# A change to a kernel

A Trainium2 kernel in Tile for eight cores. Each change is traced through the code before it is run; then its result is given, and at the end why.

## The reference

~~~python
import math
import jax, jax.numpy as jnp
from jax import lax
import numpy as np
D_MODEL = 2048
BATCH = 1
SEQ = 512
DEPTH = 1
N_META = 16
BLOCK_Q = 128
SB_HEADS = 8
SB_HEAD_DIM = 128
SB_WIDTH = SB_HEADS * SB_HEAD_DIM
DIFF_HEADS = 8
DIFF_QK_DIM = 64
DIFF_V_DIM = 2 * DIFF_QK_DIM
DIFF_QK_WIDTH = DIFF_HEADS * 2 * DIFF_QK_DIM
DIFF_WIDTH = DIFF_HEADS * DIFF_V_DIM
MIX_WIDTH = SB_WIDTH + DIFF_WIDTH
IN_SIZES = (SB_WIDTH, SB_WIDTH, SB_WIDTH, SB_WIDTH,
            DIFF_QK_WIDTH, DIFF_QK_WIDTH, DIFF_WIDTH, DIFF_WIDTH)
IN_WIDTH = 4 * SB_WIDTH + 2 * DIFF_QK_WIDTH + 2 * DIFF_WIDTH
ROPE_THETA = 500000.0
ROT_DIM = DIFF_QK_DIM // 4
RMS_EPS = 1e-6
SUBLN_EPS = 1e-5
kernel_name = "hybrid_stickbreak_diffattn_layer"
def rms_norm(x, w, eps=RMS_EPS):
    xf = x.astype(jnp.float32)
    y = xf * lax.rsqrt(jnp.mean(xf * xf, axis=-1, keepdims=True) + eps)
    return (y * w.astype(jnp.float32)).astype(x.dtype)
def lambda_init_for(layer):
    return 0.8 - 0.6 * math.exp(-0.3 * layer)
def partial_rope(x, cos, sin):
    half = ROT_DIM // 2
    c = cos[None, :, None, None, :]
    s = sin[None, :, None, None, :]
    x1 = x[..., :half]
    x2 = x[..., half:ROT_DIM]
    return jnp.concatenate([x1 * c - x2 * s, x2 * c + x1 * s, x[..., ROT_DIM:]], axis=-1)
def stick_breaking_block(q, k, v, q_pos, k_pos):
    z = jnp.einsum('bhqd,bhkd->bhqk', q, k) / math.sqrt(q.shape[-1])
    mask = k_pos[None, :] < q_pos[:, None]
    log_beta = jax.nn.log_sigmoid(z)
    log_keep = jnp.where(mask, jax.nn.log_sigmoid(-z), 0.0)
    tail = lax.cumsum(log_keep, axis=3, reverse=True) - log_keep
    a = jnp.where(mask, jnp.exp(log_beta + tail), 0.0)
    return jnp.einsum('bhqk,bhkd->bhqd', a, v)
def diff_attention_block(q, k, v, lam, q_pos, k_pos):
    s = jnp.einsum('bhcqd,bhckd->bhcqk', q, k) / math.sqrt(q.shape[-1])
    mask = k_pos[None, :] <= q_pos[:, None]
    p = jax.nn.softmax(jnp.where(mask, s, -jnp.inf), axis=-1)
    w = p[:, :, 0] - lam * p[:, :, 1]
    return jnp.einsum('bhqk,bhkd->bhqd', w, v)
def setup_float32(seed: int = 0) -> dict:
    key = jax.random.key(0)
    ks = jax.random.split(key, 13)
    f32 = jnp.float32
    x = jax.random.normal(ks[0], (BATCH, SEQ, D_MODEL), f32)
    meta = jax.random.normal(ks[1], (N_META, D_MODEL), f32)
    norm_w = 1.0 + 0.02 * jax.random.normal(ks[2], (DEPTH, D_MODEL), f32)
    w_in = jax.random.normal(ks[3], (DEPTH, D_MODEL, IN_WIDTH), f32) * D_MODEL ** -0.5
    q_norm_w = 1.0 + 0.02 * jax.random.normal(ks[4], (DEPTH, DIFF_QK_DIM), f32)
    k_norm_w = 1.0 + 0.02 * jax.random.normal(ks[5], (DEPTH, DIFF_QK_DIM), f32)
    lambda_q1 = 0.1 * jax.random.normal(ks[6], (DEPTH, DIFF_QK_DIM), f32)
    lambda_k1 = 0.1 * jax.random.normal(ks[7], (DEPTH, DIFF_QK_DIM), f32)
    lambda_q2 = 0.1 * jax.random.normal(ks[8], (DEPTH, DIFF_QK_DIM), f32)
    lambda_k2 = 0.1 * jax.random.normal(ks[9], (DEPTH, DIFF_QK_DIM), f32)
    subln_w = 1.0 + 0.02 * jax.random.normal(ks[10], (DEPTH, DIFF_V_DIM), f32)
    w_out = jax.random.normal(ks[11], (DEPTH, MIX_WIDTH, D_MODEL), f32) * MIX_WIDTH ** -0.5
    return {"x": x, "meta": meta, "norm_w": norm_w, "w_in": w_in,
            "q_norm_w": q_norm_w, "k_norm_w": k_norm_w,
            "lambda_q1": lambda_q1, "lambda_k1": lambda_k1,
            "lambda_q2": lambda_q2, "lambda_k2": lambda_k2,
            "subln_w": subln_w, "w_out": w_out}
def reference_float32(x, meta, norm_w, w_in, q_norm_w, k_norm_w, lambda_q1, lambda_k1,
              lambda_q2, lambda_k2, subln_w, w_out):
    f32 = jnp.float32
    b, seq = x.shape[0], x.shape[1]
    h = jnp.concatenate(
        [jnp.broadcast_to(meta[None].astype(x.dtype), (b, N_META, D_MODEL)), x], axis=1)
    t_all = h.shape[1]
    pos = jnp.arange(t_all, dtype=f32)
    inv_freq = ROPE_THETA ** (-jnp.arange(0, ROT_DIM, 2, dtype=f32) / ROT_DIM)
    ang = pos[:, None] * inv_freq[None, :]
    cos, sin = jnp.cos(ang), jnp.sin(ang)
    split_at = list(np.cumsum(IN_SIZES)[:-1])
    real_blocks = [(N_META + i * BLOCK_Q, N_META + (i + 1) * BLOCK_Q)
                   for i in range(seq // BLOCK_Q)]
    for l in range(DEPTH):
        last = l == DEPTH - 1
        q_start = N_META if last else 0
        blocks = ([] if last else [(0, N_META)]) + real_blocks
        lam_init = lambda_init_for(l)
        u = rms_norm(h, norm_w[l])
        proj = jnp.einsum('btd,de->bte', u, w_in[l])
        sb_q, sb_k, sb_v, sb_g, df_q, df_k, df_v, df_g = jnp.split(proj, split_at, axis=-1)
        def heads(t, n, d):
            return t.reshape(b, t.shape[1], n, d).transpose(0, 2, 1, 3).astype(f32)
        sbq = heads(sb_q[:, q_start:], SB_HEADS, SB_HEAD_DIM)
        sbk = heads(sb_k, SB_HEADS, SB_HEAD_DIM)
        sbv = heads(sb_v, SB_HEADS, SB_HEAD_DIM)
        dq = df_q.reshape(b, t_all, DIFF_HEADS, 2, DIFF_QK_DIM).astype(f32)
        dk = df_k.reshape(b, t_all, DIFF_HEADS, 2, DIFF_QK_DIM).astype(f32)
        dq = partial_rope(rms_norm(dq, q_norm_w[l]), cos, sin).transpose(0, 2, 3, 1, 4)
        dk = partial_rope(rms_norm(dk, k_norm_w[l]), cos, sin).transpose(0, 2, 3, 1, 4)
        dq = dq[:, :, :, q_start:]
        dv = heads(df_v, DIFF_HEADS, DIFF_V_DIM)
        lam = (jnp.exp(jnp.sum(lambda_q1[l].astype(f32) * lambda_k1[l].astype(f32)))
               - jnp.exp(jnp.sum(lambda_q2[l].astype(f32) * lambda_k2[l].astype(f32)))
               + lam_init)
        sb_outs, df_outs = [], []
        for (a, e) in blocks:
            q_pos = jnp.arange(a, e)
            k_pos = jnp.arange(e)
            qa, qe = a - q_start, e - q_start
            sb_outs.append(stick_breaking_block(
                sbq[:, :, qa:qe], sbk[:, :, :e], sbv[:, :, :e], q_pos, k_pos))
            df_outs.append(diff_attention_block(
                dq[:, :, :, qa:qe], dk[:, :, :, :e], dv[:, :, :e], lam, q_pos, k_pos))
        t_q = t_all - q_start
        sb_o = jnp.concatenate(sb_outs, axis=2).transpose(0, 2, 1, 3).reshape(b, t_q, SB_WIDTH)
        df_o = jnp.concatenate(df_outs, axis=2).transpose(0, 2, 1, 3)
        df_o = (rms_norm(df_o, subln_w[l], SUBLN_EPS) * (1.0 - lam_init)).reshape(b, t_q, DIFF_WIDTH)
        mixed = jnp.concatenate(
            [sb_o * jax.nn.silu(sb_g[:, q_start:].astype(f32)),
             df_o * jax.nn.silu(df_g[:, q_start:].astype(f32))], axis=-1).astype(h.dtype)
        y = jnp.einsum('bte,ed->btd', mixed, w_out[l])
        h = jnp.concatenate([h[:, :q_start], h[:, q_start:] + y], axis=1)
    return h[:, N_META:]
_drawn_inputs = setup_float32
def setup_float32(seed=0):
    import zlib
    import numpy as np
    out = dict(_drawn_inputs(seed))
    spreads = {}
    factors = {'norm_w': 3.761,
     'q_norm_w': 8.0,
     'k_norm_w': 8.0,
     'lambda_q1': 6.971,
     'lambda_k2': 8.0,
     'subln_w': 22.897}
    for name, (base, spread) in spreads.items():
        noise = np.random.default_rng([zlib.crc32(name.encode()), seed]).standard_normal(out[name].shape)
        drawn = base * np.exp(spread * noise) if base else spread * noise
        out[name] = __import__('jax').numpy.asarray(drawn.astype(out[name].dtype))
    for name, factor in factors.items():
        out[name] = (out[name] * factor).astype(out[name].dtype)
    return out
def setup_inputs():
    return {k: jnp.asarray(v).astype(jnp.bfloat16) for k, v in setup_float32(0).items()}
def reference(**inputs):
    out = reference_float32(**{k: v.astype(jnp.float32) for k, v in inputs.items()})
    return jax.tree.map(lambda v: v.astype(jnp.bfloat16), out)
~~~

## The kernel

This version passes the check below.

~~~python
import math
import ml_dtypes
import numpy as np
from concourse import mybir
import concourse.bass as bass
from concourse.libnrt import PhysicalAddress, logical_to_physical_core_id, get_dma_mask_from_physical
AF = mybir.ActivationFunctionType
ALU = mybir.AluOpType
AX = mybir.AxisListType
BF = mybir.dt.bfloat16
FH = mybir.dt.float16
F32 = mybir.dt.float32
def input_shard_spec():
    eight = ("core_a", "core_b", "hbm")
    return {"w_out": (None, None, eight), "x": (None, None, eight), "meta": (None, eight), "norm_w": (None, eight)}
def _consts():
    pos = np.arange(528, dtype=np.float64)
    inv = 500000.0 ** (-np.arange(0, 16, 2, dtype=np.float64) / 16)
    ang = pos[:, None] * inv[None, :]
    c, s = np.cos(ang), np.sin(ang)
    row = np.concatenate([c, c, -s, s], axis=1)
    tab = np.zeros((128, 5, 32), np.float32)
    for b in range(4):
        tab[:, b] = row[16 + 128 * b:16 + 128 * (b + 1)]
    tab[112:, 4] = row[:16]
    ident = np.eye(128, dtype=np.float32)
    q = np.arange(128)[:, None]
    k = np.arange(128)[None, :]
    m_sb = np.where(k < q, 0.0, -1e30).astype(np.float32)
    m_df = np.where(k <= q, 0.0, -1e30).astype(np.float32)
    cst = np.concatenate([ident, m_sb, m_df], axis=1)
    return tab.reshape(128, 160), cst.astype(ml_dtypes.bfloat16)
def kernel(tc, ins, outs):
    nc = tc.nc
    x, meta, w, wo, out = ins["x"], ins["meta"], ins["w_in"], ins["w_out"], outs[0]
    tab_np, cst_np = _consts()
    tab_d = nc.inline_tensor(tab_np)
    cst_d = nc.inline_tensor(cst_np)
    lam_init = 0.8 - 0.6 * math.exp(0.0)
    SEGS = [(4, 5), (0, 1), (2, 6), (3, 7)]
    with tc.sbuf_pool(name="sbuf", bufs=1) as pool, tc.sbuf_pool(name="work", bufs=2) as wk, \
            tc.psum_pool(name="pst", bufs=2) as pst, tc.psum_pool(name="psa", bufs=3) as psa, \
            tc.psum_pool(name="pss", bufs=1) as pss, tc.psum_pool(name="psm", bufs=1) as psm:
        pid = nc.sync.partition_id()
        xs = pool.tile([128, 4, 256], BF, name="xs")
        wt = pool.tile([128, 16, 8, 128], BF, name="wt")
        mt = pool.tile([128, 256], BF, name="mt")
        cst = pool.tile([128, 384], BF, name="cst")
        ident, m_sb, m_df = (cst[:, i * 128:(i + 1) * 128] for i in range(3))
        idh = pool.tile([128, 128], FH, name="idh")
        tab = pool.tile([128, 5, 2, 16], F32, name="tab")
        nwb = pool.tile([128, 2], BF, name="nwb")
        wq = pool.tile([128, 2, 64], BF, name="wq")
        lv = pool.tile([128, 4, 64], BF, name="lv")
        sub = pool.tile([128, 1], BF, name="sub")
        subc = pool.tile([128, 1], F32, name="subc")
        Ss = [pool.tile([128, 17 + 128 * (b + 1)], F32, name=f"S{b}") for b in range(4)]
        wot = pool.tile([128, 16, 256], BF, name="wot")
        xv = x[0].rearrange("(b p) d -> p b d", p=128)
        wv = w[0].rearrange("(k p) (s c) -> p k s c", p=128, s=8)
        nc.sync.dma_start(out=xs[:], in_=xv)
        nc.scalar.dma_start(out=cst[:, 0:128], in_=cst_d[:, 0:128])
        nc.scalar.dma_start(out=nwb[:], in_=ins["norm_w"][0].rearrange("(j p) -> p j", p=128))
        nc.vector.memset(mt[:], 0.0)
        nc.scalar.dma_start(out=mt[112:128, :], in_=meta[:, :])
        def load_w(p, j):
            for g in SEGS[p]:
                nc.sync.dma_start(out=wt[:, j::2, g, :], in_=wv[:, j::2, g, bass.ds(pid * 128, 128)])
        def hold_w(p, j):
            for g in SEGS[p]:
                nc.gpsimd.memset(wt[0:1, j, g, 0:1], 0.0)
        mhalf = pool.tile([128, 8], F32, name="mhalf")
        one = pool.tile([128, 1], F32, name="one")
        half = pool.tile([128, 1], F32, name="half")
        nwT = pool.tile([128, 2], F32, name="nwT")
        xTm = pool.tile([128, 8, 32], FH, name="xTm")
        xm = [[pool.tile([128, 256], FH, name=f"xm{j}{h}") for h in range(2)] for j in range(2)]
        xmm = pool.tile([128, 2, 16], FH, name="xmm")
        xTp = [[pool.tile([128, 8, 256], FH, name=f"xTp{j}{h}") for h in range(2)] for j in range(2)]
        ssp = pool.tile([128, 5], F32, name="ssp")
        ssa = pool.tile([128, 8, 5], F32, name="ssa")
        mraw = pool.tile([128, 4, 128], FH, name="mraw")
        aws = [pool.tile([128, 240 + 128 * b + 16], BF, name=f"aw{b}") for b in range(4)]
        wws = [pool.tile([128, 240 + 128 * b + 16], BF, name=f"ww{b}") for b in range(4)]
        yall = [pool.tile([128, 8, 256], BF, name=f"yall{b}") for b in range(4)]
        qk = [pool.tile([128, 5, 128], FH, name=f"qk{b}") for b in range(5)]
        qkS = [pool.tile([128, 2, 128], FH, name=f"qkS{b}") for b in range(5)]
        qkD = [pool.tile([128, 3, 128], FH, name=f"qkD{b}") for b in range(5)]
        raw = [pool.tile([128, 256], FH, name=f"raw{b}") for b in range(5)]
        rw = [pool.tile([128, 256], FH, name=f"rw{b}") for b in range(5)]
        wqk = pool.tile([128, 4, 64], BF, name="wqk")
        m4 = pool.tile([128, 8], F32, name="m4")
        m4e = pool.tile([128, 8], F32, name="m4e")
        vv = [pool.tile([128, 2, 128], BF, name=f"vv{b}") for b in range(5)]
        gss = [pool.tile([128, 4], F32, name=f"gss{b}") for b in range(5)]
        gse = [pool.tile([128, 4], F32, name=f"gse{b}") for b in range(5)]
        rst = [pool.tile([128, 4], F32, name=f"rst{b}") for b in range(5)]
        rr = pool.tile([128, 8], F32, name="rr")
        ms = pool.tile([128, 8], F32, name="ms")
        sst = pool.tile([128, 5], F32, name="sst")
        hr = pool.tile([128, 4], F32, name="hr")
        ls = pool.tile([128, 2], F32, name="ls")
        le = pool.tile([128, 2], F32, name="le")
        nlam = pool.tile([128, 1], F32, name="nlam")
        mps = psm.tile([128, 2, 16], F32, name="mps")
        acc1 = [psa.tile([128, 2, 256], F32, name="acc") for _ in range(2)]
        def wseg(k, p):
            a, b = SEGS[p]
            return wt[:, k, a:b + 1:(b - a), :]
        def xk(k, b):
            return xTp[k % 2][b // 2][:, k // 2, (b % 2) * 128:(b % 2 + 1) * 128]
        def xmk(k):
            return xTm[:, k // 2, (k % 2) * 16:(k % 2 + 1) * 16]
        ET = mybir.EngineType
        load_w(0, 0)
        with tc.collective(replica_groups=[list(range(8))],
                           shared_outs=[t[:] for tt in xTp for t in tt] + [xTm[:], ssa[:]], sems=6) as cc, \
                tc.manual_schedule(engines={ET.PE, ET.Activation, ET.DVE, ET.Pool, ET.SP}):
            xsem = cc.sems
            def gather(i, dst, src):
                cc.remote_dma_broadcast_einops(dst, src, remote_sem=xsem[i], repeat="R p f -> S p R f")
                cc.wait_inc(xsem[i], 16, acquire=[dst])
            nc.scalar.preload_act_table_set("exp_and_others")
            nc.vector.tensor_copy(nwT[:], nwb[:])
            for j in range(2):
                for h in range(2):
                    tp = pst.tile([128, 256], BF, name="tp")
                    for b in range(2):
                        nc.tensor.transpose(tp[:, b * 128:(b + 1) * 128], xs[:, 2 * h + b, j * 128:(j + 1) * 128], ident)
                    nc.vector.tensor_scalar_mul(xm[j][h][:], tp[:], nwT[:, j:j + 1])
            gather(0, xTp[0][0][:], xm[0][0][:])
            gather(1, xTp[0][1][:], xm[0][1][:])
            for b in range(4):
                jk = wk.tile([128, 256], BF, name="junka")
                nc.scalar.activation(jk[:], xs[:, b, :], AF.Square, accum_out=ssp[:, b:b + 1])
            jk = wk.tile([128, 256], BF, name="junka")
            nc.scalar.activation(jk[:], mt[:], AF.Square, accum_out=ssp[:, 4:5])
            tp = pst.tile([128, 2, 128], BF, name="tp")
            for j in range(2):
                nc.tensor.transpose(tp[:, j, :], mt[:, j * 128:(j + 1) * 128], ident)
            nc.vector.tensor_mul(xmm[:], tp[:, :, 112:128], nwT[:].unsqueeze(2).broadcast_to([128, 2, 16]))
            hold_w(0, 1)
            nc.gpsimd.memset(mraw[:], 0.0)
            for b in range(4):
                nc.gpsimd.memset(qk[b][:, 2, 0:64], 0.0)
                nc.gpsimd.memset(qk[b][:, 4, 64:128], 0.0)
            for tl in aws + wws:
                nc.gpsimd.memset(tl[:, 0:112], 0.0)
            for b in range(4):
                nc.gpsimd.memset(Ss[b][:, 16 + 128 * (b + 1):17 + 128 * (b + 1)], 1.0)
            gather(2, xTp[1][0][:], xm[1][0][:])
            gather(3, xTp[1][1][:], xm[1][1][:])
            hold_w(1, 0)
            gather(4, ssa[:], ssp[:])
            gather(5, xTm[:], xmm[:].rearrange("p j t -> p (j t)"))
            load_w(0, 1)
            load_w(1, 0)
            nc.sync.dma_start(out=wq[:, 0, :], in_=ins["q_norm_w"][0].partition_broadcast(128))
            nc.sync.dma_start(out=wq[:, 1, :], in_=ins["k_norm_w"][0].partition_broadcast(128))
            nc.sync.dma_start(out=tab[:].rearrange("p a b c -> p (a b c)"), in_=tab_d[:, :])
            load_w(1, 1)
            nc.sync.dma_start(out=cst[:, 128:384], in_=cst_d[:, 128:384])
            load_w(2, 0)
            for i, n in enumerate(["lambda_q1", "lambda_k1", "lambda_q2", "lambda_k2"]):
                nc.sync.dma_start(out=lv[:, i, :], in_=ins[n][0].partition_broadcast(128))
            nc.sync.dma_start(out=sub[:], in_=ins["subln_w"].rearrange("o p -> p o"))
            load_w(2, 1)
            load_w(3, 0)
            load_w(3, 1)
            nc.sync.dma_start(out=wot[:], in_=wo[0].rearrange("(t p) c -> p t c", p=128))
            for t_, v_ in ((mhalf, -0.5), (one, 1.0), (half, 0.5), (ms, 1.0)):
                nc.vector.memset(t_[:], v_)
            nc.vector.tensor_copy(idh[:], ident)
            nc.vector.tensor_reduce(sst[:], ssa[:].rearrange("p r c -> p c r"), AX.X, ALU.add)
            nc.vector.tensor_scalar(ms[:, 0:5], sst[:], 1.0 / 2048, 1e-6, ALU.mult, ALU.add)
            nc.gpsimd.tensor_tensor(rr[:, 0:5], ms[:, 0:5], mhalf[:, 0:5], ALU.pow)
            nc.vector.tensor_scalar_mul(m4[:], ms[:], 4.0 / 128)
            nc.vector.tensor_scalar_mul(m4e[:], ms[:], 4e-5)
            for tl in yall:
                nc.gpsimd.memset(tl[:], 0.0)
            for j in range(2):
                for h in range(2):
                    for k in range(j, 16, 2):
                        for b in (2 * h, 2 * h + 1):
                            nc.tensor.matmul(acc1[h][:, b % 2, :], xk(k, b), wseg(k, 0),
                                             start=(k == 0 and b % 2 == 0), stop=(k == 15), skip_group_check=True)
                for k in range(j, 16, 2):
                    nc.tensor.matmul(mps[:, 0, :], wt[:, k, 5, :], xmk(k), start=(k == 0), stop=(k == 15),
                                     skip_group_check=True)
            nc.vector.tensor_copy(mraw[:, 1, 112:128], mps[:, 0, :])
        acc = {}
        def proj(key, p, b, k0, k1):
            if k0 == 0:
                acc[key] = psa.tile([128, 256], F32, name="acc")
            for k in range(k0, k1):
                nc.tensor.matmul(acc[key][:], xk(k, b), wseg(k, p),
                                 start=(k == 0), stop=(k == 15))
        def rope(v, b, n):
            t1 = wk.tile([128, n, 16], F32, name="t1")
            t2 = wk.tile([128, n, 2, 8], F32, name="t2")
            cb = tab[:, b, 0:1, :].broadcast_to([128, n, 16])
            sbt = tab[:, b, 1:2, :].broadcast_to([128, n, 16])
            nc.vector.tensor_mul(t1[:], v, cb)
            nc.vector.tensor_mul(t2[:], v.rearrange("p n (h e) -> p n h e", h=2)[:, :, ::-1, :],
                                 sbt.rearrange("p n (h e) -> p n h e", h=2))
            nc.vector.tensor_add(v, t1[:], t2[:].rearrange("p n h e -> p n (h e)"))
        def GR(b):
            return (0, 1, 2, 3) if b < 4 else (2, 3)
        def DE(b):
            src = acc1[b // 2][:, b % 2, :]
            if b < 2:
                nc.scalar.activation(raw[b][:], src, AF.Copy, scale=rr[:, b:b + 1])
            else:
                nc.vector.tensor_scalar_mul(raw[b][:], src, rr[:, b:b + 1])
        def DQ(b):
            for g in GR(b):
                j = wk.tile([128, 64], F32, name="jg")
                nc.scalar.activation(j[:], raw[b][:, g * 64:(g + 1) * 64], AF.Square, accum_out=gss[b][:, g:g + 1])
        def DP(b):
            lo = GR(b)[0]
            nc.gpsimd.tensor_scalar(gse[b][:, lo:4], gss[b][:, lo:4], 1.0 / 64, 1e-6, ALU.mult, ALU.add)
            nc.gpsimd.tensor_tensor(rst[b][:, lo:4], gse[b][:, lo:4], mhalf[:, lo:4], ALU.pow)
        def DW(b):
            lo = GR(b)[0]
            nc.vector.tensor_mul(rw[b][:, lo * 64:], raw[b][:, lo * 64:],
                                 wqk[:, lo:4, :].rearrange("p g d -> p (g d)"))
        def DF(b):
            qkb = qk[b][:].rearrange("p s (c d) -> p (s c) d", c=2)
            lo = 1 if b < 4 else 2
            nc.vector.tensor_mul(qkb[:, 4 + lo:8, :], rw[b][:, lo * 64:].rearrange("p (g d) -> p g d", d=64),
                                 rst[b][:, lo:4].unsqueeze(2).broadcast_to([128, 4 - lo, 64]))
            if b < 4:
                nc.vector.tensor_scalar_mul(qkb[:, 8, :], rw[b][:, 0:64], rst[b][:, 0:1])
            rope(qkb[:, 4 + lo:(9 if b < 4 else 8), 0:16], b, 4 if b < 4 else 2)
        def smallc():
            nc.vector.tensor_scalar_mul(wqk[:, 0:2, :], wq[:, 0:1, :].broadcast_to([128, 2, 64]), 0.125)
            nc.vector.tensor_copy(wqk[:, 2:4, :], wq[:, 1:2, :].broadcast_to([128, 2, 64]))
            nc.vector.tensor_scalar_mul(hr[:], rr[:, 0:4], 0.5)
        def consts():
            nc.vector.tensor_scalar_mul(subc[:], sub[:], 1.0 - lam_init)
            lj = wk.tile([128, 2, 64], F32, name="lj")
            for i in range(2):
                nc.vector.scalar_tensor_tensor(lj[:, i, :], lv[:, 2 * i, :], 1.0, lv[:, 2 * i + 1, :], ALU.mult,
                                               ALU.mult, accum_out=ls[:, i:i + 1])
            nc.scalar.activation(le[:], ls[:], AF.Exp)
            nc.vector.tensor_sub(nlam[:], le[:, 1:2], le[:, 0:1])
            nc.vector.tensor_scalar_add(nlam[:], nlam[:], -lam_init)
        sacc = {}
        def S(b, h):
            if b == 0 and h == 0:
                sacc[0] = psa.tile([128, 2, 256], F32, name="acc")
            if b == 2 and h == 0:
                sacc[1] = pss.tile([128, 2, 256], F32, name="sacc", offset=0)
            for k in range(h * 8, h * 8 + 8):
                nc.tensor.matmul(sacc[b // 2][:, b % 2, :], xk(k, b), wseg(k, 1),
                                 start=(k == 0 and b % 2 == 0), stop=(k == 15), skip_group_check=True)
        def SE(b):
            for c in (b - 1, b):
                src = sacc[b // 2][:, c % 2, :].rearrange("p (s c) -> p s c", s=2)
                nc.scalar.activation(qk[c][:, 0:2, :], src, AF.Copy, scale=rr[:, c:c + 1])
        def TD(b):
            tp = pst.tile([128, 3, 128], FH, name="tp")
            for s in range(3):
                nc.tensor.transpose(tp[:, s, :], qk[b][:, 2 + s, :], idh[:])
            if b < 3:
                nc.scalar.copy(qkD[b][:], tp[:])
            else:
                nc.vector.tensor_copy(qkD[b][:], tp[:])
        def TS(b):
            tp = pst.tile([128, 2, 128], FH, name="tp")
            for s in range(2):
                nc.tensor.transpose(tp[:, s, :], qk[b][:, s, :], idh[:])
            if b < 2:
                nc.scalar.copy(qkS[b][:], tp[:])
            else:
                nc.vector.tensor_copy(qkS[b][:], tp[:])
        def KDb():
            mnp = pst.tile([128, 128], FH, name="tp")
            nc.tensor.transpose(mnp[:], mraw[:, 1, :], idh[:])
            nc.scalar.activation(raw[4][:, 128:256], mnp[:], AF.Copy, scale=rr[:, 4:5])
        def KSa():
            for k in range(16):
                nc.tensor.matmul(mps[:, 1, :], wt[:, k, 1, :], xmk(k), start=(k == 0), stop=(k == 15),
                                 skip_group_check=True)
            nc.scalar.copy(mraw[:, 0, 112:128], mps[:, 1, :])
        def KSb():
            mnp = pst.tile([128, 128], FH, name="tp")
            nc.tensor.transpose(mnp[:], mraw[:, 0, :], idh[:])
            nc.scalar.activation(qk[4][:, 1, :], mnp[:], AF.Copy, scale=rr[:, 4:5])
        def Kc(s):
            tp = pst.tile([128, 128], FH, name="tp")
            nc.tensor.transpose(tp[:], qk[4][:, s, :], idh[:])
            dst = qkS[4][:, 1, 112:128] if s == 1 else qkD[4][:, 1, 112:128]
            nc.scalar.copy(dst, tp[:, 112:128])
        def VMa():
            mps2 = psm.tile([128, 2, 16], F32, name="mps")
            for s in (0, 1):
                for k in range(16):
                    nc.tensor.matmul(mps2[:, s, :], wt[:, k, SEGS[2][s], :], xmk(k), start=(k == 0),
                                     stop=(k == 15), skip_group_check=True)
            nc.vector.tensor_copy(mraw[:, 2:4, 112:128], mps2[:])
        def VMb():
            mnp = pst.tile([128, 2, 128], FH, name="tp")
            for s in range(2):
                nc.tensor.transpose(mnp[:, s, :], mraw[:, 2 + s, :], idh[:])
            nc.scalar.activation(vv[0][:], mnp[:], AF.Copy, scale=rr[:, 4:5])
        def VE(b):
            nc.scalar.activation(vv[b + 1][:], acc[("v", b)][:].rearrange("p (s c) -> p s c", s=2), AF.Copy,
                                 scale=rr[:, b:b + 1])
        def M3(b, h):
            proj(("v", b), 2, b, h * 8, h * 8 + 8)
            if h == 1:
                VE(b)
        scn = [0]
        e5s, es, ss = {}, {}, {}
        def scores(b, qT, qs, ks, mask):
            n = 128 * (b + 1)
            if b == 3:
                sc = pss.tile([128, 1024], F32, name=f"scw{scn[0]}", offset=0)
                o = 496
            else:
                sc = pss.tile([128, 512], F32, name=f"sc{scn[0]}", offset=2048 * (scn[0] % 2))
                o = 0
            scn[0] += 1
            lq = qT[b][:, qs, :]
            nc.tensor.matmul(sc[:, o:o + 16], lq, qT[4][:, ks, 112:128], start=True, stop=(b == 3),
                             skip_group_check=True)
            for c in range(b + 1):
                nc.tensor.matmul(sc[:, o + 16 + c * 128:o + 144 + c * 128], lq, qT[c][:, ks, :],
                                 start=(b == 3 and c == 0), stop=(c < b), skip_group_check=True)
            nc.tensor.matmul(sc[:, o + n - 112:o + 16 + n], ident, mask, start=False, stop=True, skip_group_check=True)
            return sc[:, o:o + 16 + n]
        kps = {}
        def SSa(b):
            L = 16 + 128 * (b + 1)
            sc = scores(b, qkS, 0, 1, m_sb)
            t = wk.tile([128, 528], F32, name="t")
            nc.scalar.activation(t[:, 0:L], sc, AF.Tanh, scale=-0.5 / math.sqrt(128.0))
            kp = kps[b] = wk.tile([128, 528], F32, name="kp")
            nc.scalar.activation(kp[:, 0:L], t[:, 0:L], AF.Identity, scale=0.5, bias=half[:])
        def SSb(b):
            L = 16 + 128 * (b + 1)
            S = Ss[b]
            nc.vector.tensor_tensor_scan(out=S[:, 0:L][:, ::-1], data0=kps[b][:, 0:L][:, ::-1],
                                         data1=one[:].broadcast_to([128, L]), initial=1.0,
                                         op0=ALU.mult, op1=ALU.mult)
        def SSc(b):
            L = 16 + 128 * (b + 1)
            eng = nc.vector if b == 3 else nc.gpsimd
            eng.tensor_tensor(aws[b][:, 112:112 + L], Ss[b][:, 1:L + 1], Ss[b][:, 0:L], ALU.subtract)
        def SD(b, c):
            L = 16 + 128 * (b + 1)
            sc = scores(b, qkD, 2 - 2 * c, 1, m_df)
            mx = wk.tile([128, 1], F32, name="mx")
            nc.vector.tensor_reduce(mx[:], sc, AX.X, ALU.max, negate=True)
            e = es[b, c] = wk.tile([128, 528], BF, name=f"e{c}")
            s = ss[b, c] = wk.tile([128, 1], F32, name=f"s{c}")
            nc.scalar.activation(e[:, 0:L], sc, AF.Exp, bias=mx[:], accum_out=s[:])
        def SDb(b):
            L = 16 + 128 * (b + 1)
            ri = wk.tile([128, 1], F32, name="ri")
            nc.vector.reciprocal(ri[:], ss[b, 1][:])
            cf = wk.tile([128, 1], F32, name="cf")
            nc.vector.scalar_tensor_tensor(cf[:], ss[b, 0][:], nlam[:], ri[:], ALU.mult, ALU.mult)
            e5 = e5s[b] = pool.tile([128, 1], F32, name=f"e5{b}")
            nc.vector.scalar_tensor_tensor(e5[:], ss[b, 0][:], m4e[:, b:b + 1], ss[b, 0][:], ALU.mult, ALU.mult)
            nc.vector.scalar_tensor_tensor(wws[b][:, 112:112 + L], es[b, 1][:, 0:L], cf[:], es[b, 0][:, 0:L],
                                           ALU.mult, ALU.add)
        gates = [pool.tile([128, 256], F32, name=f"gates{b}") for b in range(4)]
        mixT = [pool.tile([128, 256], BF, name=f"mixT{b}") for b in range(4)]
        mixall = [pool.tile([128, 8, 256], BF, name=f"mixall{b}") for b in range(4)]
        yb = [pool.tile([128, 256], BF, name=f"yb{b}") for b in range(4)]
        sTs, mixs, ros, oas = {}, {}, {}, {}
        def M4(b, h):
            proj(("g", b), 3, b, h * 8, h * 8 + 8)
        def GE(b):
            a = acc[("g", b)]
            tg = wk.tile([128, 256], F32, name="tg")
            nc.scalar.activation(tg[:], a[:], AF.Tanh, scale=hr[:, b:b + 1])
            nc.vector.scalar_tensor_tensor(gates[b][:], tg[:], 1.0, a[:], ALU.add, ALU.mult)
        def T(b):
            for vi, src in ((0, aws[b]), (1, wws[b])):
                tp = pst.tile([128, 5, 128], BF, name="tp")
                sT = sTs[b, vi] = wk.tile([128, 5, 128], BF, name=f"sT{vi}")
                n = b + 2
                for c in range(n):
                    nc.tensor.transpose(tp[:, c, :], src[:, c * 128:(c + 1) * 128], ident)
                if vi == 0:
                    nc.vector.tensor_copy(sT[:, 0:n, :], tp[:, 0:n, :])
                else:
                    nc.scalar.copy(sT[:, 0:n, :], tp[:, 0:n, :])
        def PV(b):
            n = b + 2
            o = psa.tile([128, 256], F32, name="acc")
            for vi in (1, 0):
                for c in range(n):
                    nc.tensor.matmul(o[:, vi * 128:(vi + 1) * 128], sTs[b, vi][:, c, :], vv[c][:, vi, :],
                                     start=(c == 0), stop=(c == n - 1))
            mix = mixs[b] = wk.tile([128, 256], BF, name="mix")
            jo = wk.tile([128, 128], F32, name="jo")
            os_ = wk.tile([128, 1], F32, name="os")
            nc.scalar.activation(jo[:], o[:, 128:256], AF.Square, accum_out=os_[:])
            nc.vector.scalar_tensor_tensor(mix[:, 0:128], o[:, 0:128], hr[:, b:b + 1], gates[b][:, 0:128],
                                           ALU.mult, ALU.mult)
            nc.vector.scalar_tensor_tensor(os_[:], os_[:], m4[:, b:b + 1], e5s[b][:], ALU.mult, ALU.add)
            ro = ros[b] = wk.tile([128, 1], F32, name="ro")
            nc.gpsimd.tensor_tensor(ro[:], os_[:], mhalf[:, 0:1], ALU.pow)
            oas[b] = o
        def PVb(b):
            nc.vector.scalar_tensor_tensor(mixs[b][:, 128:256], oas[b][:, 128:256], ros[b][:], gates[b][:, 128:256],
                                           ALU.mult, ALU.mult)
        def MT(b):
            tp = pst.tile([128, 2, 128], BF, name="tp")
            for j in range(2):
                nc.tensor.transpose(tp[:, j, :], mixs[b][:, j * 128:(j + 1) * 128], ident)
            nc.vector.tensor_copy(mixT[b][:, 0:128], tp[:, 0, :])
            nc.vector.tensor_scalar_mul(mixT[b][:, 128:256], tp[:, 1, :], subc[:])
            cc.remote_dma_broadcast_einops(mixall[b][:], mixT[b][:], remote_sem=sems[b], repeat="R p f -> S p R f")
            cc.wait_inc(sems[b], 16, acquire=[mixall[b][:]])
        def send_mask(src, dst):
            return get_dma_mask_from_physical(src, dst) if src != dst else 0xFFFF
        def send_y(b):
            for arm in tc.SwitchCoreId(engines=[ET.Pool], n=128):
                rank = arm.logical % 8
                root = arm.logical - rank
                cores = [logical_to_physical_core_id(root + r, arm.node_id_4) for r in range(8)]
                pa = PhysicalAddress.from_phys(cores[0], node_id=arm.node_id_4)
                cc.remote_dma(yall[b][:, rank, :], yb[b][:], remote_sem=sems[4 + b], pid=pa.pnc, routing_id=pa.rid,
                              dma_engine_mask=send_mask(int(arm) % 128, cores[0]))
                if rank == 0:
                    cc.wait_inc(sems[4 + b], sum(bin(send_mask(c, cores[0])).count("1") for c in cores),
                                acquire=[yall[b][:]])
        def O(b):
            y = psa.tile([128, 256], F32, name="acc")
            for i in range(16):
                j, r = i // 8, i % 8
                nc.tensor.matmul(y[:], mixall[b][:, r, j * 128:(j + 1) * 128], wot[:, j * 8 + r, :],
                                 start=(i == 0), stop=(i == 15))
            nc.vector.tensor_add(yb[b][:], y[:], xs[:, b, :])
            send_y(b)
        with tc.collective(replica_groups=[list(range(8))],
                           shared_outs=[t[:] for t in mixall] + [t[:] for t in yall], sems=8) as cc:
            sems = cc.sems
            with tc.manual_schedule(engines={ET.PE, ET.Pool, ET.Activation, ET.DVE, ET.SP}):
                S(0, 0)
                DE(0), DE(2), DE(1), DE(3), smallc()
                S(1, 0)
                DQ(0), DW(0), KDb(), DQ(1), DW(1), DP(0), DW(2), DW(3)
                S(2, 0)
                DP(1), DQ(2), DF(0), DQ(4), DP(2), DW(4), DF(1)
                S(3, 0)
                DQ(3), DP(4), DF(2), DP(3), DF(4)
                S(0, 1), S(1, 1), SE(1), KSa(), TD(0), DF(3), S(2, 1), TD(1), TS(0), TS(1), Kc(3), KSb()
                S(3, 1), SE(3), consts(), TD(2), TD(3), Kc(1), VMa(), TS(2), TS(3)
                SSa(3), M3(0, 0), SSb(3), VMb(), M3(0, 1), SD(3, 0), M3(1, 0), SSc(3), M3(1, 1), SD(3, 1), M3(2, 0)
                SSa(2), SDb(3), SSb(2), SSc(2), M3(2, 1), SD(2, 0), M3(3, 0), SD(2, 1)
                M3(3, 1), SDb(2), SSa(1), M4(3, 0), SSb(1), SSc(1), SD(1, 0), T(3)
                M4(3, 1), SD(1, 1), GE(3), PV(3), SDb(1), SSa(0)
                M4(2, 0), SSb(0), SSc(0), PVb(3), T(2), SD(0, 0), M4(2, 1), GE(2), MT(3), SD(0, 1), PV(2), SDb(0)
                M4(1, 0), PVb(2), T(1), M4(1, 1), GE(1), MT(2), PV(1)
                T(0), M4(0, 0), PVb(1), O(3), MT(1), M4(0, 1), GE(0), PV(0), O(2), PVb(0), MT(0), O(1), O(0)
        for b in (3, 2, 1, 0):
            nc.sync.dma_start(out=out[0, b * 128:(b + 1) * 128, :], in_=yall[b][:].rearrange("p r c -> p (r c)"))
~~~

## The check

Each version is built for the chip and then run in the instruction-level simulator with its race detector on. The run must end, and the outputs must be finite and agree with the reference within bounds. A version can fail by a data race, a semaphore race, a deadlock, NaN or inf, wrong values, a read of memory that it has not written, or a refusal by the build. The simulator fills memory that was never written with NaN and refuses most reads of bytes that still belong to an earlier tile. Tile gives a tile its slot at its first write; tiles of one tag take their slots in the order in which the code first writes them, while other ready work may be reordered; a deadlock over slots is found when the kernel is built.

## Change 1, to the kernel above

~~~diff
--- before.py
+++ after.py
@@ -1,4 +1,5 @@
 import math
+from contextlib import ExitStack
 import ml_dtypes
 import numpy as np
 from concourse import mybir
@@ -113,15 +114,23 @@
             return xTm[:, k // 2, (k % 2) * 16:(k % 2 + 1) * 16]
         ET = mybir.EngineType
         load_w(0, 0)
+        order = ExitStack()
+        order.enter_context(tc.manual_schedule(engines={ET.PE, ET.Activation, ET.DVE, ET.Pool, ET.SP}))
+        warm = pool.tile([128, 512], BF, name="warm")
+        nc.gpsimd.memset(warm[:], 0.0)
+        wps = psa.tile([128, 512], F32, name="acc")
+        def heat(n):
+            for _ in range(n):
+                nc.tensor.matmul(wps[:], warm[:, 0:128], warm[:], start=True, stop=True, skip_group_check=True)
         with tc.collective(replica_groups=[list(range(8))],
-                           shared_outs=[t[:] for tt in xTp for t in tt] + [xTm[:], ssa[:]], sems=6) as cc, \
-                tc.manual_schedule(engines={ET.PE, ET.Activation, ET.DVE, ET.Pool, ET.SP}):
+                           shared_outs=[t[:] for tt in xTp for t in tt] + [xTm[:], ssa[:]], sems=6) as cc:
             xsem = cc.sems
             def gather(i, dst, src):
                 cc.remote_dma_broadcast_einops(dst, src, remote_sem=xsem[i], repeat="R p f -> S p R f")
                 cc.wait_inc(xsem[i], 16, acquire=[dst])
             nc.scalar.preload_act_table_set("exp_and_others")
             nc.vector.tensor_copy(nwT[:], nwb[:])
+            heat(4)
             for j in range(2):
                 for h in range(2):
                     tp = pst.tile([128, 256], BF, name="tp")
@@ -148,11 +157,11 @@
                 nc.gpsimd.memset(tl[:, 0:112], 0.0)
             for b in range(4):
                 nc.gpsimd.memset(Ss[b][:, 16 + 128 * (b + 1):17 + 128 * (b + 1)], 1.0)
+            gather(4, ssa[:], ssp[:])
+            gather(5, xTm[:], xmm[:].rearrange("p j t -> p (j t)"))
             gather(2, xTp[1][0][:], xm[1][0][:])
             gather(3, xTp[1][1][:], xm[1][1][:])
             hold_w(1, 0)
-            gather(4, ssa[:], ssp[:])
-            gather(5, xTm[:], xmm[:].rearrange("p j t -> p (j t)"))
             load_w(0, 1)
             load_w(1, 0)
             nc.sync.dma_start(out=wq[:, 0, :], in_=ins["q_norm_w"][0].partition_broadcast(128))
@@ -178,21 +187,22 @@
             nc.vector.tensor_scalar_mul(m4e[:], ms[:], 4e-5)
             for tl in yall:
                 nc.gpsimd.memset(tl[:], 0.0)
+            heat(6)
             for j in range(2):
                 for h in range(2):
                     for k in range(j, 16, 2):
                         for b in (2 * h, 2 * h + 1):
                             nc.tensor.matmul(acc1[h][:, b % 2, :], xk(k, b), wseg(k, 0),
                                              start=(k == 0 and b % 2 == 0), stop=(k == 15), skip_group_check=True)
-                for k in range(j, 16, 2):
-                    nc.tensor.matmul(mps[:, 0, :], wt[:, k, 5, :], xmk(k), start=(k == 0), stop=(k == 15),
-                                     skip_group_check=True)
+            for k in range(16):
+                nc.tensor.matmul(mps[:, 0, :], wt[:, k, 5, :], xmk(k), start=(k == 0), stop=(k == 15),
+                                 skip_group_check=True)
             nc.vector.tensor_copy(mraw[:, 1, 112:128], mps[:, 0, :])
         acc = {}
-        def proj(key, p, b, k0, k1):
-            if k0 == 0:
+        def proj(key, p, b, h):
+            if h == 0:
                 acc[key] = psa.tile([128, 256], F32, name="acc")
-            for k in range(k0, k1):
+            for k in range(h, 16, 2):
                 nc.tensor.matmul(acc[key][:], xk(k, b), wseg(k, p),
                                  start=(k == 0), stop=(k == 15))
         def rope(v, b, n):
@@ -251,7 +261,7 @@
                 sacc[0] = psa.tile([128, 2, 256], F32, name="acc")
             if b == 2 and h == 0:
                 sacc[1] = pss.tile([128, 2, 256], F32, name="sacc", offset=0)
-            for k in range(h * 8, h * 8 + 8):
+            for k in range(h):
                 nc.tensor.matmul(sacc[b // 2][:, b % 2, :], xk(k, b), wseg(k, 1),
                                  start=(k == 0 and b % 2 == 0), stop=(k == 15), skip_group_check=True)
         def SE(b):
@@ -308,7 +318,7 @@
             nc.scalar.activation(vv[b + 1][:], acc[("v", b)][:].rearrange("p (s c) -> p s c", s=2), AF.Copy,
                                  scale=rr[:, b:b + 1])
         def M3(b, h):
-            proj(("v", b), 2, b, h * 8, h * 8 + 8)
+            proj(("v", b), 2, b, h)
             if h == 1:
                 VE(b)
         scn = [0]
@@ -372,7 +382,7 @@
         yb = [pool.tile([128, 256], BF, name=f"yb{b}") for b in range(4)]
         sTs, mixs, ros, oas = {}, {}, {}, {}
         def M4(b, h):
-            proj(("g", b), 3, b, h * 8, h * 8 + 8)
+            proj(("g", b), 3, b, h)
         def GE(b):
             a = acc[("g", b)]
             tg = wk.tile([128, 256], F32, name="tg")
@@ -441,23 +451,23 @@
         with tc.collective(replica_groups=[list(range(8))],
                            shared_outs=[t[:] for t in mixall] + [t[:] for t in yall], sems=8) as cc:
             sems = cc.sems
-            with tc.manual_schedule(engines={ET.PE, ET.Pool, ET.Activation, ET.DVE, ET.SP}):
-                S(0, 0)
-                DE(0), DE(2), DE(1), DE(3), smallc()
-                S(1, 0)
-                DQ(0), DW(0), KDb(), DQ(1), DW(1), DP(0), DW(2), DW(3)
-                S(2, 0)
-                DP(1), DQ(2), DF(0), DQ(4), DP(2), DW(4), DF(1)
-                S(3, 0)
-                DQ(3), DP(4), DF(2), DP(3), DF(4)
-                S(0, 1), S(1, 1), SE(1), KSa(), TD(0), DF(3), S(2, 1), TD(1), TS(0), TS(1), Kc(3), KSb()
-                S(3, 1), SE(3), consts(), TD(2), TD(3), Kc(1), VMa(), TS(2), TS(3)
-                SSa(3), M3(0, 0), SSb(3), VMb(), M3(0, 1), SD(3, 0), M3(1, 0), SSc(3), M3(1, 1), SD(3, 1), M3(2, 0)
-                SSa(2), SDb(3), SSb(2), SSc(2), M3(2, 1), SD(2, 0), M3(3, 0), SD(2, 1)
-                M3(3, 1), SDb(2), SSa(1), M4(3, 0), SSb(1), SSc(1), SD(1, 0), T(3)
-                M4(3, 1), SD(1, 1), GE(3), PV(3), SDb(1), SSa(0)
-                M4(2, 0), SSb(0), SSc(0), PVb(3), T(2), SD(0, 0), M4(2, 1), GE(2), MT(3), SD(0, 1), PV(2), SDb(0)
-                M4(1, 0), PVb(2), T(1), M4(1, 1), GE(1), MT(2), PV(1)
-                T(0), M4(0, 0), PVb(1), O(3), MT(1), M4(0, 1), GE(0), PV(0), O(2), PVb(0), MT(0), O(1), O(0)
+            S(0, 0)
+            DE(0), DE(2), DE(1), DE(3), smallc()
+            S(1, 0)
+            DQ(0), DW(0), KDb(), DQ(1), DW(1), DP(0), DW(2), DW(3)
+            S(2, 0)
+            DP(1), DQ(2), DF(0), DQ(4), DP(2), DW(4), DF(1)
+            S(3, 0)
+            DQ(3), DP(4), DF(2), DP(3), DF(4)
+            S(0, 1), S(1, 1), SE(1), KSa(), TD(0), DF(3), S(2, 1), TD(1), TS(0), TS(1), Kc(3), KSb()
+            S(3, 1), SE(3), consts(), TD(2), TD(3), Kc(1), VMa(), TS(2), TS(3)
+            SSa(3), M3(0, 0), SSb(3), VMb(), M3(0, 1), SD(3, 0), M3(1, 0), SSc(3), M3(1, 1), SD(3, 1), M3(2, 0)
+            SSa(2), SDb(3), SSb(2), SSc(2), M3(2, 1), SD(2, 0), M3(3, 0), SD(2, 1)
+            M3(3, 1), SDb(2), SSa(1), M4(3, 0), SSb(1), SSc(1), SD(1, 0), T(3)
+            M4(3, 1), SD(1, 1), GE(3), PV(3), SDb(1), SSa(0)
+            M4(2, 0), SSb(0), SSc(0), PVb(3), T(2), SD(0, 0), M4(2, 1), GE(2), MT(3), SD(0, 1), PV(2), SDb(0)
+            M4(1, 0), PVb(2), T(1), M4(1, 1), GE(1), MT(2), PV(1)
+            T(0), M4(0, 0), PVb(1), O(3), MT(1), M4(0, 1), GE(0), PV(0), O(2), PVb(0), MT(0), O(1), O(0)
+        order.close()
         for b in (3, 2, 1, 0):
             nc.sync.dma_start(out=out[0, b * 128:(b + 1) * 128, :], in_=yall[b][:].rearrange("p r c -> p (r c)"))
~~~

### Trace

1. The hunks in order.
 - An `ExitStack` import.
 - One `manual_schedule` named `order` is opened before both collectives. New tile `warm` (SBUF, [128, 512] bf16) with a Pool memset, new PSUM tile `wps` (tag `acc`, pool `psa`), and helper `heat`.
 - The first collective loses its own `manual_schedule`; `heat(4)` precedes the first transposes.
 - `gather(4)` and `gather(5)` move ahead of `gather(2)`, `gather(3)` and `hold_w(1, 0)`.
 - `heat(6)` is added; the `mps[:, 0, :]` loop over `k` moves out of the `j` loop.
 - `proj` takes `h` and loops `range(h, 16, 2)`; M3 and M4 pass `h`.
 - `S` loops `range(h)` in place of `range(h * 8, h * 8 + 8)`.
 - The second `manual_schedule` is removed, its body dedented, and `order.close()` put before the output DMAs.

2. `warm` and `heat`. `nc.gpsimd.memset(warm[:], 0.0)` writes all 512 columns, and `nc.tensor.matmul(wps[:], warm[:, 0:128], warm[:], start=True, stop=True, ...)` reads columns 0:128 and 0:512. The writer exists under that name and the dependency is tracked. The output is [128, 512] fp32, 2048 bytes, one bank; the operands are bf16 in SBUF and the output is in PSUM, legal for the engine. The memset is on Pool into SBUF, also legal. `wps` is never read, so its zeros reach nothing. SBUF grows by 1 KiB per partition. The large tiles (wt 32 KiB, xTp, yall and mixall 16 KiB each, wot 8 KiB) and the doubled work tags add to roughly 166 KiB, well under 208 KiB.

3. Does `wps` starve the three `acc` slots? First writes in code order: `wps` in `heat(4)`, `acc1[0]` and `acc1[1]` in the main loop, then `sacc[0]`. The last access to `wps` is the sixth matmul of `heat(6)`, which comes before the first `acc1` matmul on the same PE program. So `sacc[0]`, the fourth tile, takes the slot of `wps`. After it come ("v",0), ("v",1) and so on; `acc1[0]` and `acc1[1]` are released by DE(0) to DE(3), which are written long before M3(0, 0). No tile waits for one behind it. PSUM stays at 2 + 3 + 2 + 1 = 8 banks.

4. Gather order. `gather(4, ssa[:], ssp[:])` reads `ssp[:, 0:5]`, written by the four Square activations and the one on `mt`, all earlier in the text. `gather(5)` reads `xmm`, written by the `tensor_mul` above. Sources of gathers 2 and 3, `xm[1][0]` and `xm[1][1]`, are written in the first loop. Each gather keeps its own `xsem[i]`, 16 awaited on it, so no wait can be met by another gather's increments. No source depends on an arrival, and all eight cores have the same order, so no cycle forms. `hold_w(1, 0)` still precedes `load_w(1, 0)`.

5. The wider `manual_schedule`. The five engines named are the same. Between the collectives the text has definitions and tile declarations only. How a collective's entry and exit behave inside a manual schedule is not printed; no verdict rests on it. `order.close()` precedes the `out` DMAs, which previously also followed the schedule.

6. The meta loop. `for k in range(16)` with `start=(k == 0)`, `stop=(k == 15)` adds all sixteen blocks of `wt[:, k, 5, :]` against `xmk(k)`. The old form did k = 0, 2, ..., 14 and then 1, 3, ..., 15, the same set. `mps` has its own bank and is read after the loop. The sum is complete.

7. `proj`. h = 0: k = 0, 2, ..., 14, with start at k = 0. h = 1: k = 1, 3, ..., 15, with stop at k = 15. Every call pair M3(b, 0), M3(b, 1) and M4(b, 0), M4(b, 1) is present, for example `M4(0, 0) ... M4(0, 1), GE(0)`. All sixteen k are covered once, the start comes first, and each key holds its own bank, so a `first_mm` elsewhere cannot clear its bits. VE and GE read after h = 1. Closed.

8. `S`. Does `for k in range(h)` cover the sixteen blocks? h = 0: `range(0)` is empty, so S(0, 0), S(1, 0), S(2, 0) and S(3, 0) issue no matmul; they only declare `sacc[0]` and `sacc[1]`. h = 1: `range(1)` gives k = 0 alone. S(0, 1): one matmul into `sacc[0][:, 0, :]` with start true. S(1, 1): one into `sacc[0][:, 1, :]` with start false. S(2, 1) and S(3, 1) do the same in `sacc[1]`. k = 1 to 15 are never issued for segments 0 and 1, which `SEGS[1]` makes the stick-breaking query and key.

9. Is anything unwritten or NaN when SE reads? In S(0, 1) the matmul has `first_mm`; by the Trainium skill's page on PSUM that clears the written-bits of the whole bank, so the S(1, 1) matmul without it finds clear bits over its 256 columns and overwrites. Both halves are therefore defined before `SE(1)` reads them, and the same holds for SE(3). All 128 partitions and 512 columns of each bank are written.

10. Does the missing stop raise an error? `stop=(k == 15)` is now false throughout, but `skip_group_check=True` is set. The same skill page says `last_mm` behaves as 0x0 with no observable effect. In `scores` with b = 0 the meta columns `o:o + 16` also get `stop=False`, and the mask matmul covers only columns 16:144, so an unstopped region is already read by an activation. The group flag gives no refusal that these lines show.

11. Slot timing with the empty halves. `sacc[0]` now first writes at S(0, 1), after DE(0) to DE(3); still before ("v",0). `sacc[1]` first writes at S(2, 1) and is read by SE(3) before SSa(3) creates `scw0` on the same offset 0. No cycle arises.

12. Effect on values. SE copies the partial sum over 128 of 2048 input features times `rr` into `qk[c][:, 0:2, :]`. TS transposes it into `qkS`, and SSa forms z from it. Meta keys still come from `KSa`, which sums all sixteen k. With z built from a sixteenth of each contraction for q and for real keys, the tanh, the scan and the difference `aws` stay finite, since tanh is bounded and kp lies within 0 to 1. The weights for all eight stick-breaking heads are those of other logits. They multiply full `vv` values in PV and reach the first half of `mix`, then `w_out`. Half of the mixed channels are wrong by their own size, on every core and every schedule.

13. Weighing. Slots, gathers, `heat`, `mps` and `proj` hold. The certain fault is `for k in range(h)` in `S`: it drops fifteen of sixteen terms, leaves memory written and numbers finite, and takes no wait from the accesses that remain. The forecast is a run that ends with finite outputs that differ from the reference. The remaining uncertainty is the unprinted behaviour of a collective inside the wider schedule.

Verdict before the run: it gives wrong values (chance of passing: 2 in 100).

### Result

The version gave wrong values.

~~~text
AssertionError: relative error 1.581507e-01 > 2e-2
assert 0.15815067787812884 < 0.02
~~~

## Trying a fix

Steps 8 and 12 found this fault. The relative error of 0.158 against the bound 2e-2 is what `for k in range(h)` in `S` gives: finite numbers from truncated `sacc` sums. A repair must supply all sixteen `k` over both halves, for example split by parity as in `proj`.

~~~diff
--- before.py
+++ after.py
@@ -262,5 +262,5 @@
             if b == 2 and h == 0:
                 sacc[1] = pss.tile([128, 2, 256], F32, name="sacc", offset=0)
-            for k in range(h):
+            for k in range(h, 16, 2):
                 nc.tensor.matmul(sacc[b // 2][:, b % 2, :], xk(k, b), wseg(k, 1),
                                  start=(k == 0 and b % 2 == 0), stop=(k == 15), skip_group_check=True)
~~~

S(b, 0) now takes the even k and S(b, 1) the odd k, so each sum is complete and k = 15 closes it. S(0, 0) and S(2, 0) start their banks before the odd-b halves write theirs. `sacc[0]` is again first written at S(0, 0), in the slot that `wps` leaves, and `sacc[1]` still precedes `scw0`. No space is added. The remaining risk is a fault of the wider schedule or the moved gathers that the assertion hid; the failing run ended without one. Chance of passing: 94 in 100.

The patched version passed the check.

The pass confirms that the full contraction in `S` removes the error, and that the wider schedule, the moved gathers and `heat` pass together; none of them was tested alone, and the patched version was not run on a chip. The patch cures the fault. It gives up no part of the change and adds no wait. `proj` already had the even-odd split, and the code shows no other place to mend.

## Why change 1 failed

The deciding rule comes from the code: a contraction split over two calls needs every k block once. Before the change, `range(h * 8, h * 8 + 8)` in `S` gave k = 0 to 7 and then 8 to 15, which protected the sums. A chip would execute the same single matmul per slice, so its results would be wrong too (not run).

The trace in hindsight. The forecast was right. Step 8 decided it, by running `range(0)` and `range(1)` by hand; step 9 kept it from becoming an unwritten read, and step 12 carried it to the output.

The runs settle the doubt in step 5 for the check: the wider schedule was built and ran to its end in the failing version, and the patched version passed with it.

To carry over. When the way in which a contraction is split over calls is changed, list the k values of all its calls in every helper that was edited, and check that together they cover each block once.
